# A change to a kernel

A Trainium2 kernel in raw Bass. Each change is traced through the code before it is run; then its result is given, and at the end why.

## The inputs

From the reference program:

~~~python
D_MODEL = 1024
BATCH = 1
SEQ = 512
DEPTH = 2
GRID_W = 64
CTX_LEN = 256
D_MIX = D_MODEL
BRANCH_W = D_MIX // 2
A_HEADS = 8
A_QK = BRANCH_W // (2 * A_HEADS)
A_V = 2 * A_QK
CONV_W = 3
C_HEADS = 8
C_HEAD_DIM = BRANCH_W // C_HEADS
NA_KH = 8
NA_KW = 16
D_GROUPS = 8
D_GROUP_W = BRANCH_W // D_GROUPS
Q_BLOCK = 128
ROPE_BASE = 10000.0
EPS = 1e-6
N_EVEN = (DEPTH + 1) // 2
N_ODD = DEPTH // 2
EVEN_IN = 8 * BRANCH_W
ODD_IN = 6 * BRANCH_W
N_MIXERS = 2
N_ATTN_LAYERS = (DEPTH + 1) // 2
N_SGU_LAYERS = DEPTH // 2
N_HEADS = 16
N_KV_HEADS = 4
HEAD_DIM = 64
Q_PER_KV = N_HEADS // N_KV_HEADS
WINDOW = 128
BLOCK = 128
Q_DIM = N_HEADS * HEAD_DIM
KV_DIM = N_KV_HEADS * HEAD_DIM
QKV_DIM = Q_DIM + 2 * KV_DIM
ALIBI_MAX_BIAS = 8.0
CHUNK = 128
SGU_HALF = 3 * D_MODEL
N_SGU_GROUPS = 8
SGU_GROUP_DIM = SGU_HALF // N_SGU_GROUPS
D_FF = 2816
CONV_WIDTH = 3
_drawn_inputs = setup_inputs
def setup_inputs(seed=0):
    out = dict(first_inputs(seed))
    for name, value in second_inputs(seed + 1).items():
        if name != "x":
            out[name + "_2"] = value
    return out
def setup_inputs(seed=0):
    import zlib
    import numpy as np
    out = dict(_drawn_inputs(seed))
    spreads = {}
    factors = {'lam_a': 8.0,
     'rpb_c': 6.061,
     'sgu_ln_g_2': 4.099,
     'sgu_ln_b_2': 8.0,
     'sgu_b_s_2': 2.931,
     'ffn_conv_b_2': 3.935}
    for name, (base, spread) in spreads.items():
        noise = np.random.default_rng([zlib.crc32(name.encode()), seed]).standard_normal(out[name].shape)
        drawn = base * np.exp(spread * noise) if base else spread * noise
        out[name] = __import__('jax').numpy.asarray(drawn.astype(out[name].dtype))
    for name, factor in factors.items():
        out[name] = (out[name] * factor).astype(out[name].dtype)
    return out
~~~

## The kernel

This version passes the check below. Parts that the changes do not touch are left out, as marked.

~~~python
import math
from contextlib import ExitStack
import numpy as np
import concourse.bass as bass
from concourse import mybir
from concourse.alu_op_type import AluOpType as ALU
ACT = mybir.ActivationFunctionType
AX = mybir.AxisListType.X
F32 = mybir.dt.float32
F32R = mybir.dt.float32r
ds = bass.ds
P = 128
# ... lines 13 to 15 left out
TA = TX + TC
# ... lines 17 to 30 left out
def _params():
    at = 0
    for name, n in (("b_mod", 48), ("pre", 16), ("post", 16), ("conv_b", 12), ("subln", 1),
# ... lines 34 to 36 left out
                    ("sinks", 16), ("lam", 128), ("pick", 2)):
# ... lines 38 to 53 left out
def build_kernel(nc, dram, out):
    with ExitStack() as ctx:
# ... lines 56 to 101 left out
        h1hi, h1lo = parts("h1hi", 0, [KT, TA]), parts("h1lo", 6144, [KT, TA])
        cx = place("ctx", 12288, [KT, TC])
        A0 = 14336
        eq, ek = place("eq", A0, [4, TA]), place("ek", A0 + 3072, [4, TA])
        ev = place("ev", A0 + 6144, [6, 512])
        hwide, esq = place("hwide", A0 + 3072, [4, 6, P]), place("esq", A0, [4, TA])
        eql, ekl = parts("eql", A0, [4, TA]), parts("ekl", A0 + 3072, [4, TA])
        ega, eob, eot = (place(k, A0 + 9216 + i * 3072, [4, TA]) for i, k in enumerate(("ega", "eob", "eot")))
# ... lines 110 to 124 left out
        ogn, ogd, oud, oot = (place(k, A0 + 8192 + i * 2048, [4, TX]) for i, k in enumerate(("ogn", "ogd", "oud", "oot")))
# ... lines 126 to 157 left out
        def staged(hp):
            return (est0[:, 0, :], est0[:, 1, :]) if hp == 0 else (eql[:, hp - 1, :], ekl[:, hp - 1, :])
# ... lines 160 to 174 left out
        mod_rows, mod_cols = sem("mod_rows"), sem("mod_cols")
# ... lines 176 to 179 left out
                 "mixpre1", "mixpost1", "ffnpre1", "ffnpost1"]
        NORM = {k: i for i, k in enumerate(NORMS)}
        BY_TILE = {"pre1": 0}
        ADDS = KT - 2
        ADDED = {k: 0 if k == "pre1" else KT - 1 if "pre" in k else ADDS for k in NORMS}
        CTX_SQ, CTX_ADD = KT, KT - 1
        ADD_AT = {k: sum(ADDED[j] for j in NORMS[:i]) for i, k in enumerate(NORMS)}
        n_sq = sem("norm_squares")
        n_acc = sem("norm_added")
        n_mm = sem("norm_summed")
        n_rt = sem("norm_root")
        n_tile = sem("norm_tile_summed")
        c_sq, c_acc, c_mm, c_rt = (sem(n) for n in ("ctx_squares", "ctx_added", "ctx_summed", "ctx_root"))
        c_full = sem("ctx_pre1_full")
        c_hi, c_ok = sem("ctx_pre1_hi"), {k: sem(f"ctx_{k}_done") for k in ("post0", "pre1")}
        rx_copied = sem("root_copied")
        out0_x = sem("out0_last_x")
        out_half = sem("out_last_half")
        cast_ahead = sem("second_panel_cast")
        n_full = {k: sem(f"{k}_full") for k in ("pre0", "pre1")}
        n_hi = {k: sem(f"{k}_hi") for k in NORMS if "pre" in k}
        n_ok = {k: sem(f"{k}_done") for k in NORMS if "pre" in k}
        n_post = sem("post_norm_done")
        POST = {k: KT * i for i, k in enumerate(k for k in NORMS if "post" in k)}
        e_free, zed, cb_in, sg_in, b_free = (sem(n) for n in ("e_free", "z_made", "cb_copied",
                                                              "gate_b_made", "b_made"))
        rot_mm, rot_done = sem("rotated"), sem("rope_done")
        mod_in, mod1_in, mod_used, late_in = ([sem(f"mod_in{i}") for i in range(6)], sem("mod1_in"),
# ... lines 208 to 214 stand in the diff
        o_free = sem("odd_free")
        fo = {k: sem(f"fourier_{k}") for k in ("const", "folded", "half", "copied", "full", "out")}
        y_free = sem("out_panels_free")
        Y_AT = {"out0": 0, "out1": 4, "wo": 8, "ffn0_out": 12, "sgu_out": 20, "ffn1_out": 28}
        v_free = sem("v_copied")
        alibi_ready, dist_in = sem("alibi_ready"), sem("dist_in")
        sa = {k: sem(f"swa_{k}") for k in ("scores", "negmax", "exp", "transposed", "copied", "copied_dve", "pv", "out",
                                           "hi", "lo", "k_hi", "k_lo", "v_prev", "inverse", "spread", "scaled",
                                           "mixed_hi", "mixed")}
        ff = {k: sem(f"ffn_{k}") for k in ("scaled", "tap", "taps", "gelu", "gated")}
        q_scaled, u_scaled = sem("qk_scaled"), sem("sgu_u_scaled")
        sg = {k: sem(f"sgu_{k}") for k in ("v", "moments", "root", "normed", "gelu", "gated",
                                           "rowsum", "ws", "rows_copied", "uhalf")}
        EVEN_UNITS = [(hp, t, a) for hp in range(4) for t in range(6) for a in range(2)]
        EVEN_MOVES = [2 if t < 4 else 1 for _, t, _ in EVEN_UNITS]
        moved = [sum(EVEN_MOVES[:u]) for u in range(len(EVEN_UNITS) + 1)]
        ROPE = [(side, j) for j in range(4) for side in range(2)]
        EV_BANK, OV_BANK = (0, 1, 4, 2, 3, 5), (0, 1, 2, 3, 4, 5)
        FOUR_BANK = (3, 4, 6, 7)
        WITH_PREV = [sum(1 for v in range(u) if v % 4) for u in range(17)]
        SWA_TILES = [u + WITH_PREV[u] for u in range(17)]
        block = ctx.enter_context(nc.Block())
        pick = par("pick", 0, 2)
        def mod_bank(layer, k):
            at = 256 * layer
            return ps[:, 6 if layer else 5 if k < 8 else 7, at:at + 256]
        @block.sync
        def _(sp):
            sp.dma_start(pc[:], dram["params"]).then_inc(params_in, 16)
            sp.dma_start(mats[:], dram["mats"]).then_inc(params_in, 16)
            sp.dma_start(x[:], dram["xT"]).then_inc(x_in, 16)
            sp.dma_start(cx[:], dram["ctxT"]).then_inc(ctx_in, 16)
            def load(phase, k, n):
                if n >= RING:
                    sp.wait_ge(panel_done, n - RING + 1)
                sp.dma_start(raw[:, n % RING, 0:WIDTH_OF[n]], dram[phase][k, :, :])\
                    .then_inc(raw_loaded[n % RING], 16)
            def load_mod0(i):
                sp.dma_start(mod_w[i // 4][:, 2 * (i % 4):2 * (i % 4) + 2, :],
                             dram["mod0"][2 * i:2 * i + 2, :, :].rearrange("k p n -> p k n")).then_inc(mod_in[i], 16)
            load("even", 0, 0)
            for i in range(4):
                load_mod0(i)
            load("even", 1, 1)
            sp.wait_ge(mod_used, 8)
            for i in range(4, 6):
                load_mod0(i)
            sp.dma_start(wave[:], dram["wave"]).then_inc(consts_in, 16)
            sp.dma_start(small[:], dram["dft64"]).then_inc(consts_in, 16)
            sp.dma_start(mask64[:], dram["mask64"]).then_inc(consts_in, 16)
            for e in range(2, 16):
                load("even", e, e)
                if e in MOD1_AFTER:
                    m = MOD1_AFTER.index(e)
                    if m:
                        sp.wait_ge(mod_used, 12 + m)
                    sp.dma_start(mraw[:], dram["mod1"][m, :, :]).then_inc(mod1_in, 16)
            def build_stack(hp):
                sp.wait_ge(ea["lo"], 2 * (hp + 1))
                if hp < 2:
                    sp.wait_ge(panel_done, 15 + hp)
                    sp.wait_ge(mod_used, 24)
                else:
                    sp.wait_ge(ea["scores"], 12 * (hp - 1))
                qhi, khi = staged(hp)
                for a in range(2):
                    q, k_high, k_low = stack(hp % 2, a)
                    for m in range(2):
                        rows = slice(64 * a + 32 * m, 64 * a + 32 * m + 32)
                        for part in range(2):
                            to = slice(64 * m + 32 * part, 64 * m + 32 * part + 32)
                            sp.dma_start(q[to, :].bitcast(F32), (qhi, eql[:, hp, :])[part][rows, :].bitcast(F32)).then_inc(ea["stack"], 16)
                            sp.dma_start(k_high[to, :].bitcast(F32), khi[rows, :].bitcast(F32)).then_inc(ea["stack"], 16)
                            sp.dma_start(k_low[to, :].bitcast(F32), ekl[rows, hp, :].bitcast(F32)).then_inc(ea["stack"], 16)
            for phase, count, width in PHASES[1:]:
                p0 = FIRST[phase]
                for k in range(count):
                    n = p0 + k
                    if (phase, k) == ("out0", 1):
                        for hp in range(4):
                            build_stack(hp)
                        sp.wait_ge(ea["scores"], 36)
                    elif (phase, k) == ("out0", 2):
                        sp.wait_ge(ea["scores"], 48)
                    elif (phase, k) == ("out1", 1):
                        sp.wait_ge(oa["scores"], 8)
                    elif (phase, k) == ("out1", 2):
                        sp.wait_ge(oa["scores"], 16)
                    elif (phase, k) == ("wo", 1):
                        sp.wait_ge(sa["scores"], 16)
                    load(phase, k, n)
                    if (phase, k) == ("out0", 2):
                        sp.dma_start(wst[:], dram["wsT"]).then_inc(late_in, 16)
                        sp.dma_start(bsb[:], dram["bs"]).then_inc(late_in, 16)
            for kt in range(KT):
                sp.wait_ge(n_post, POST["ffnpost1"] + kt + 1)
                sp.dma_start(out[:, kt, :], x[:, kt, :]).then_inc(out_done, 16)
            sp.wait_ge(out_done, 16 * KT)
        @block.tensor
        def _(pe):
# ... lines 315 to 328 left out
            def feature_panel(n, banks, cbank, hi, lo, kts=range(KT), between=None):
                pe.wait_ge(split_done, n + 1)
                for j in range(2):
                    if j and between is not None:
                        between()
                    for i, kt in enumerate(kts):
# ... lines 335 to 338 left out
            def paced_panel(n, banks, cbank, hi, lo, parts_made, kts=range(KT)):
                pe.wait_ge(split_done, n + 1)
                for i, kt in enumerate(kts):
# ... lines 342 to 346 left out
                if cbank is not None:
                    for i, kt in enumerate(kts):
# ... lines 349 to 383 left out
            def wide_second_half(n, banks, hi, lo):
                pe.wait_ge(split_done, n + 1)
                for t, bank in enumerate(banks):
# ... lines 387 to 405 left out
            def mod_columns(layer, k):
# ... lines 407 to 412 left out
                last.then_inc(mod_cols, 1)
# ... lines 414 to 418 left out
            def last_out_panel(n, banks, hi, lo, norm, kts=range(KT)):
                pe.wait_ge(split_done, n + 1)
                for j in range(2):
                    for i, kt in enumerate(kts):
# ... lines 423 to 446 left out
            def spread(key, tiles):
# ... lines 448 to 468 left out
            def first_panel(kts):
                for kt in kts:
                    pe.wait_ge(n_ok["pre0"], kt + 1)
                    x_part(0, 0, 0, kt, h1hi, h1lo, kt == 0, kt == KT - 1)
                    ctx_part(0, 4, 0, kt, h1hi, h1lo, kt == 0, kt == KT - 1)
                    x_part(0, 1, 1, kt, h1hi, h1lo, kt == 0, kt == KT - 1)
# ... lines 475 to 478 left out
            for g in range(4):
# ... lines 480 to 486 left out
                if g == 0:
                    spread("pre0", range(6))
# ... lines 489 to 494 left out
            for kt in range(KT):
                last = ctx_part(0, 4, 1, kt, h1hi, h1lo, kt == 0, kt == KT - 1)
            last.then_inc(panel_done, 1)
            def even_panel(e):
# ... lines 499 to 501 left out
                elif e >= 10:
                    pe.wait_ge((zed, b_free)[s], (e - 8) // 2)
                elif e in (2, 3):
                    pe.wait_ge(e_free, e - 1)
                if e == 4:
                    pe.wait_ge(split_done, e + 1)
                    for t in range(6):
                        if t in (0, 3):
                            pe.wait_ge(e_free, 3 + t // 3)
                        last = wide_tile(e, 0, EV_BANK[t], t, h1hi, h1lo)
                    last.then_inc(panel_done, 1)
                elif e == 5:
                    wide_second_half(e, EV_BANK, h1hi, h1lo)
                else:
                    feature_panel(e, (2 * s, 2 * s + 1), 4 + s, h1hi, h1lo)
# ... lines 517 to 521 left out
            for e in range(2, 16):
                if 4 <= e < 12:
# ... lines 524 to 527 left out
                    pe.matmul(ps[:, 7, :], rot, (eq, ek)[side][:, j, 0:TX], start=True, stop=True).then_inc(rot_mm, 1)
# ... lines 529 to 583 left out
            def even_transposes(u, kts, n):
                if n:
                    pe.wait_ge(ea["copied"], n)
                for i, kt in enumerate(kts):
# ... lines 588 to 590 left out
            pe.wait_ge(b_free, 4)
# ... lines 592 to 596 left out
            for u, (hp, t, a) in enumerate(EVEN_UNITS):
                if u < last_unit - 1:
                    even_scores(u + 2)
                if u:
                    even_transposes(u - 1, range(4, 6), moved[u] - 1)
                if u >= 3:
                    even_pv((u - 3) // 2, (u - 3) % 2)
                pe.wait_ge(ea["probs"], u + 1)
                if t < 4:
                    even_transposes(u, range(4), moved[u])
            even_pv((last_unit - 2) // 2, 1)
            even_transposes(last_unit, range(4, 6), moved[last_unit + 1] - 1)
            even_pv(last_unit // 2, 0)
            even_pv(last_unit // 2, 1)
            def head_sums(t):
                pe.wait_ge(ea["sq"], t + 1)
                for c in range(6):
                    last = pe.matmul(ps[:, 6, 16 * t + 2 * c:16 * t + 2 * c + 2], esq[:, t, c * P:(c + 1) * P],
                                     blk[:, 0:P:64], start=True, stop=True)
                last.then_inc(ea["sums"], 1)
            def head_spread(t):
                pe.wait_ge(ea["inverse"], t + 1)
                if t:
                    pe.wait_ge(ea["normed"], t)
                for c in range(6):
                    last = pe.matmul(ps[:, 6 + c // 4, c % 4 * P:c % 4 * P + P], hwide[:, t, c, :], ident,
                                     start=True, stop=True)
                last.then_inc(ea["spread"], 1)
            p0 = FIRST["out0"]
            kts0 = (4, 5, 6, 7, 0, 1, 2, 3)
            def out0_pair(i):
                kt = kts0[i]
# ... lines 629 to 635 stand in the diff
                        last = ctx_part(p0 + k, 4 + k, j, kt, h1hi, h1lo, i == 0 and j == 0, i == KT - 1,
                                        skip_group_check=True)
                    if i == KT - 1:
                        last.then_inc(panel_done, 1)
            out0_pair(0)
            for t in range(4):
                head_sums(t)
            out0_pair(1)
            pe.wait_ge(ea["out"], 8)
            for t in range(4):
                head_spread(t)
                out0_pair(2 + t)
            out0_pair(6)
            out0_pair(7)
            def out_projection(phase, norm, hi, lo, parts_made, kts=range(KT)):
                p0 = FIRST[phase]
                for k in range(4):
                    s = k % 2
                    if k >= 2:
                        pe.wait_ge(y_free, Y_AT[phase] + k - 1)
                        pe.wait_ge(n_sq, KT * NORM[norm] + 2 * (k - 1))
                    if k == 0:
                        paced_panel(p0, (0, 1), None, hi, lo, parts_made, kts)
                    elif k < 3:
                        feature_panel(p0 + k, (2 * s, 2 * s + 1), None, hi, lo, kts)
                    else:
                        last_out_panel(p0 + k, (2 * s, 2 * s + 1), hi, lo, norm, kts)
            pe.wait_ge(y_free, Y_AT["out0"] + 1)
            pe.wait_ge(n_sq, KT * NORM["post0"] + 2)
            pe.wait_ge(c_sq, CTX_SQ + 2)
            feature_panel(p0 + 2, (0, 1), 4, h1hi, h1lo, kts0)
# ... lines 667 to 670 left out
            for j in range(2):
                for i, kt in enumerate(kts0):
                    last = x_part(p0 + 3, 2 + j, j, kt, h1hi, h1lo, i == 0, i == KT - 1)
            last.then_inc(out0_x, 1)
            for i, kt in enumerate(kts0):
                ctx_part(p0 + 3, 5, 0, kt, h1hi, h1lo, i == 0, i == KT - 1)
            acc_sums("post0")
            last_sums("post0")
            for i, kt in enumerate(kts0):
                last = ctx_part(p0 + 3, 5, 1, kt, h1hi, h1lo, i == 0, i == KT - 1)
            last.then_inc(panel_done, 1)
            spread("post0", range(4))
            ctx_sums(0)
            sums_by_tile("pre1", range(4))
            spread("pre1", range(4))
            p0 = FIRST["odd"]
            paced_pair(p0, h1hi, h1lo, n_ok["pre1"])
            ctx_spread(0)
            feature_panel(p0 + 2, (4, 5), None, h1hi, h1lo)
            pe.wait_ge(o_free, 1)
            feature_panel(p0 + 3, (0, 1), None, h1hi, h1lo)
            ctx_sums(1)
            pe.wait_ge(o_free, 2)
            feature_panel(p0 + 4, (2, 3), None, h1hi, h1lo, between=lambda: ctx_spread(1))
            pe.wait_ge(o_free, 3)
            feature_panel(p0 + 5, (4, 5), None, h1hi, h1lo)
            pe.wait_ge(o_free, 5)
            pe.wait_ge(c_ok["pre1"], KT)
            feature_panel(p0 + 6, (0, 1), 2, h1hi, h1lo)
            pe.wait_ge(o_free, 6)
            feature_panel(p0 + 7, (4, 5), 3, h1hi, h1lo)
            pe.wait_ge(split_done, p0 + 9)
            for t in range(6):
                if t in (0, 3):
                    pe.wait_ge(o_free, 7 + t // 3)
                last = wide_tile(p0 + 8, 0, OV_BANK[t], t, h1hi, h1lo)
            last.then_inc(panel_done, 1)
            wide_second_half(p0 + 9, OV_BANK, h1hi, h1lo)
            feature_panel(p0 + 10, (6, 7), None, h1hi, h1lo)
# ... lines 710 to 720 left out
            feature_panel(p0 + 11, (0, 1), None, h1hi, h1lo)
# ... lines 722 to 728 left out
            for f in range(4):
# ... lines 730 to 738 left out
                pe.matmul(ps[:, b, 0:257], fourx[0:1, f * P:f * P + P], dft_mid, start=False, stop=True)\
                    .then_inc(fo["full"], 1)
# ... lines 741 to 791 left out
            def odd_spread(hp):
                pe.wait_ge(oa["inverse"], hp + 1)
# ... lines 794 to 799 left out
                last.then_inc(oa["spread"], 1)
# ... lines 801 to 822 left out
            for i, kt in enumerate(kts1):
                if i == 2:
                    pe.wait_ge(oa["normed"], 1)
                    odd_spread(3)
                pe.wait_ge(oa["mixed_d"] if i < 4 else oa["mixed"], i % 4 + 1)
# ... lines 828 to 832 left out
            pe.wait_ge(oa["normed"], 4)
# ... lines 834 to 839 left out
            spread("post1", range(4))
# ... lines 841 to 843 left out
            feature_panel(p0 + 2, (4, 5), None, h2hi, h2lo, between=lambda: spread("mixpre0", range(4)))
# ... lines 845 to 891 left out
            def swa_spread(u):
                pe.wait_ge(sa["inverse"], u + 1)
# ... lines 894 to 901 left out
                last.then_inc(sa["spread"], 1)
# ... lines 903 to 915 left out
            out_projection("wo", "mixpost0", h2hi, h2lo, sa["mixed"])
            last_sums("mixpost0")
            spread("mixpost0", range(4))
            def ffn(layer):
# ... lines 920 to 922 left out
                feature_panel(p0 + 2, (4, 5), None, h2hi, h2lo,
                              between=lambda: spread(f"ffnpre{layer}", range(4)))
# ... lines 925 to 930 left out
            def long_out(phase, norm, kts, gated, made=0):
# ... lines 932 to 949 left out
                spread(norm, range(4))
# ... lines 951 to 964 left out
            spread("mixpre1", range(4))
# ... lines 966 to 983 left out
            for k in range(12):
# ... lines 985 to 990 left out
                if k == 0:
                    pe.wait_ge(sg["normed"], 4)
# ... lines 993 to 1004 left out
        def _(act):
# ... lines 1006 to 1037 left out
            def hi_parts(key, hi, layer):
                for kt in range(KT):
                    full = sq[kt % 2]
                    act.wait_ge(n_full[key], kt + 1)
                    copy(hi[:, kt, 0:TX], full[:, 0:TX], bias=modc[layer][:, kt, 0:1]).then_inc(n_hi[key], 1)
# ... lines 1043 to 1051 left out
            def mod_row(layer, k):
                n = 12 * layer + k
                act.wait_ge(mod_used, n + 1)
                if n >= 2:
                    act.wait_ge(mod_cols, n - 1)
# ... lines 1057 to 1074 left out
            for kt in range(KT):
                full = sq[kt % 2]
                act.wait_ge(n_full["pre0"], 2 * (kt + 1))
                copy(h1hi[:, kt, TX:TA], full[:, TX:TA], bias=modc[0][:, kt, 1:2]).then_inc(n_hi["pre0"], 1)
                copy(h1hi[:, kt, 0:TX], full[:, 0:TX], bias=modc[0][:, kt, 0:1]).then_inc(n_hi["pre0"], 1)
# ... lines 1080 to 1088 left out
            for e in range(8):
# ... lines 1090 to 1104 left out
                else:
                    dst = (eq, ek, None, ega)[e // 2][:, 2 * s:2 * s + 2, :]
# ... lines 1107 to 1115 left out
            def even_hi(hp):
                if hp:
                    act.wait_ge(ea["stack"], 384 * hp)
                for hi, full in zip(staged(hp), (eq, ek)):
                    copy(hi, full[:, hp, :]).then_inc(ea["hi"], 1)
            for j in range(4):
                e = 8 + 2 * j
                act.wait_ge(panel_done, e + 1)
                step(copy(eob[:, j, TX:TA], ps[:, 4, 0:TC]))
                tell(copy(eob[:, j, 0:TX], ps[:, 0, :]), cb_in, j + 1)
# ... lines 1126 to 1131 left out
                if j:
                    act.wait_ge(b_free, j)
# ... lines 1134 to 1139 left out
            act.wait_ge(ea["lam"], 1)
            tell(copy(lam4[:, 0:2], lam4[:, 0:2], ACT.Exp), ea["lam_exp"], 1)
# ... lines 1142 to 1170 left out
            for u, (hp, t, a) in enumerate(EVEN_UNITS):
# ... lines 1172 to 1232 left out
            hi_parts("pre1", h1hi, 1)
# ... lines 1234 to 1262 left out
            for kt in range(KT):
                act.wait_ge(c_full, kt + 1)
                copy(h1hi[:, kt, TX:TA], sq[kt % 2][:, TX:TA], bias=modc[1][:, kt, 1:2]).then_inc(c_hi, 1)
# ... lines 1266 to 1292 left out
            for f in range(4):
                act.wait_ge(fo["full"], f + 1)
# ... lines 1295 to 1316 left out
            for p in range(16):
# ... lines 1318 to 1327 left out
                if 4 <= p < 8:
                    f = p - 4
                    copy(o1hi[:, 4 + f, :], ogd[:, f, :]).then_inc(oa["mixed_hi"], 1)
            for hp in range(4):
                act.wait_ge(oa["normed"], hp + 1)
                copy(o1hi[:, hp, :], oot[:, hp, :]).then_inc(oa["mixed_hi"], 1)
# ... lines 1334 to 1369 left out
            def swa_hi(g):
                act.wait_ge(sa["scaled"], 4 * (g + 1))
                for t in range(2 * g, 2 * g + 2):
                    copy(h2hi[:, t, :], so[:, t, :]).then_inc(sa["mixed_hi"], 1)
# ... lines 1374 to 1437 left out
        def _(dve):
# ... lines 1439 to 1446 left out
            def split_at(n):
                if n < N_PANELS:
# ... lines 1449 to 1451 left out
                    tell(dve.tensor_tensor(wlo[:, slot, 0:width].bitcast(F32R), raw[:, slot, 0:width],
                                           whi[:, slot, 0:width], ALU.subtract), split_done, n + 1)
# ... lines 1454 to 1462 left out
            def split_tensor(hi, lo, at, full, done=None, value=None):
                step(dve.tensor_copy(hi[at], full))
                ins = dve.tensor_tensor(lo[at], full, hi[at].bitcast(F32), ALU.subtract)
                tell(ins, done, value) if done is not None else step(ins)
# ... lines 1467 to 1472 left out
            def pre_norm(key, hi, lo, mul, shift):
                dve.wait_ge(n_mm, 2 * NORM[key] + 2)
                def low(kt):
                    full = sq[kt % 2]
                    dve.wait_ge(n_hi[key], kt + 1)
                    dve.scalar_tensor_tensor(out=lo[:, kt, 0:TX], in0=full[:, 0:TX], scalar=shift(kt, 0),
                                             in1=hi[:, kt, 0:TX].bitcast(F32), op0=ALU.add, op1=ALU.subtract)\
                        .then_inc(n_ok[key], 1)
                for kt in range(KT):
                    full = sq[kt % 2]
                    if kt >= 2:
                        dve.wait_ge(n_ok[key], kt - 1)
                    dve.scalar_tensor_tensor(out=full[:, 0:TX], in0=x[:, kt, :], scalar=mul(kt, 0), in1=rx,
# ... lines 1486 to 1490 left out
            def ctx_pre_norm(hi, lo, mul, shift):
                dve.wait_ge(c_mm, 4)
                def low(kt):
                    dve.wait_ge(c_hi, kt + 1)
                    dve.scalar_tensor_tensor(out=lo[:, kt, TX:TA], in0=sq[kt % 2][:, TX:TA], scalar=shift(kt),
                                             in1=hi[:, kt, TX:TA].bitcast(F32), op0=ALU.add, op1=ALU.subtract)\
# ... lines 1497 to 1506 left out
            def normed(key, y, kt, mul):
# ... lines 1508 to 1510 left out
            def post_norm(key, y, copied, mul):
# ... lines 1512 to 1514 left out
                for kt in range(KT):
                    normed(key, y, kt, mul)
            def post_then_scaled(post, y, copied, mul, pre, gain):
                def low(kt):
                    dve.wait_ge(n_hi[pre], kt + 1)
                    dve.scalar_tensor_tensor(out=h2lo[:, kt, :], in0=x[:, kt, :], scalar=gain(kt),
                                             in1=h2hi[:, kt, :].bitcast(F32), op0=ALU.mult, op1=ALU.subtract)\
# ... lines 1522 to 1525 left out
                for kt in range(KT):
                    normed(post, y, kt, mul)
# ... lines 1528 to 1548 left out
            tell(dve.tensor_tensor(wlo[:, 0, :].bitcast(F32R), raw[:, 0, :], whi[:, 0, :], ALU.subtract), split_done, 1)
# ... lines 1550 to 1563 left out
            def modulation_pair(g):
                dve.wait_ge(mod_cols, 2 * g + 2)
# ... lines 1566 to 1573 left out
            def first_low(kt):
                full = sq[kt % 2]
                dve.wait_ge(n_hi["pre0"], 2 * (kt + 1))
                step(dve.scalar_tensor_tensor(out=h1lo[:, kt, TX:TA], in0=full[:, TX:TA], scalar=modc[0][:, kt, 1:2],
                                              in1=h1hi[:, kt, TX:TA].bitcast(F32), op0=ALU.add, op1=ALU.subtract))
                tell(dve.scalar_tensor_tensor(out=h1lo[:, kt, 0:TX], in0=full[:, 0:TX], scalar=modc[0][:, kt, 0:1],
                                              in1=h1hi[:, kt, 0:TX].bitcast(F32), op0=ALU.add, op1=ALU.subtract),
                     n_ok["pre0"], kt + 1)
            for g in range(4):
                modulation_pair(g)
                if g == 0:
                    dve.wait_ge(n_mm, 2)
                for kt in range(2 * g, 2 * g + 2):
                    full = sq[kt % 2]
                    dve.scalar_tensor_tensor(out=full[:, TX:TA], in0=cx[:, kt, :], scalar=amul[:, kt, 1:2], in1=rc0,
                                             op0=ALU.mult, op1=ALU.mult).then_inc(n_full["pre0"], 1)
                    dve.scalar_tensor_tensor(out=full[:, 0:TX], in0=x[:, kt, :], scalar=amul[:, kt, 0:1], in1=rx,
                                             op0=ALU.mult, op1=ALU.mult).then_inc(n_full["pre0"], 1)
                for kt in range(2 * g, 2 * g + 2):
                    first_low(kt)
            dve.wait_ge(cast_ahead, 1)
            tell(dve.tensor_tensor(wlo[:, 1, :].bitcast(F32R), raw[:, 1, :], whi[:, 1, :], ALU.subtract), split_done, 2)
            for n in range(2, 4):
                split_at(n)
            dve.wait_ge(mod_cols, 12)
            modulation(0, 16, 24, 5)
            output_scale(0)
            dve.wait_ge(consts_in, 48)
            def rope(n):
                side, j = ROPE[n]
                src, tmp = (eq, ek)[side][:, j, 0:TX], acc[:, 0:TX]
                dve.wait_ge(rot_mm, n + 1)
# ... lines 1606 to 1616 stand in the diff
                split_at(n)
            step(dve.memset(zpad[:, 0:771], 0.0))
            rope(3)
            for j in range(4):
                if j < 2:
                    rope(4 + 2 * j)
                split_at(9 + 2 * j)
                dve.wait_ge(cb_in, j + 1)
                step(dve.tensor_tensor(zpad[:, 514:770], eob[:, j, TX:TA], ps[:, 4, TC:2 * TC], ALU.mult))
                tell(dve.tensor_tensor(zpad[:, 1:513], eob[:, j, 0:TX], ps[:, 1, :], ALU.mult), zed, j + 1)
                if j < 2:
                    rope(5 + 2 * j)
                if j < 3:
                    split_at(10 + 2 * j)
                cw = [par("conv_b", 4 * tap_i + j) for tap_i in range(3)]
                step(dve.tensor_scalar(ycv[:, 0:769], zpad[:, 1:770], cw[1], None, ALU.mult))
                for a in (0, 2):
                    step(dve.scalar_tensor_tensor(out=ycv[:, 0:769], in0=zpad[:, a:a + 769], scalar=cw[a],
                                                  in1=ycv[:, 0:769], op0=ALU.mult, op1=ALU.add))
                if j == 3:
# ... lines 1637 to 1644 stand in the diff
                step(dve.tensor_tensor(eob[:, j, TX:TA], sgb[:, TX:TA], ycv[:, 513:769], ALU.mult))
                tell(dve.tensor_tensor(eob[:, j, 0:TX], sgb[:, 0:TX], ycv[:, 0:512], ALU.mult), b_free, j + 1)
            dve.wait_ge(ea["lam_exp"], 1)
            step(dve.tensor_tensor(lam4[:, 2:3], lam4[:, 1:2], lam4[:, 0:1], ALU.subtract))
            step(dve.tensor_scalar(lam4[:, 3:4], lam4[:, 2:3], -LAM0, None, ALU.add))
            def even_max(u):
                b, o = 3 * (u % 2), 2 * (u % 4)
                dve.wait_ge(ea["scores"], u + 1)
                if EVEN_UNITS[u][1] < 4:
                    scr = ps[:, b:b + 3, :].rearrange("p b n -> p (b n)").rearrange("p (m n) -> p m n", m=2)
                else:
                    scr = ps[:, b:b + 2, 0:TC]
                dve.tensor_reduce(stat[:, o:o + 2], scr, AX, ALU.max, negate=True).then_inc(ea["negmax"], 1)
            def gated_head(t):
                step(dve.scalar_tensor_tensor(out=ega[:, t, :], in0=eot[:, t, :], scalar=subl[:, 0:1], in1=ega[:, t, :],
                                              op0=ALU.mult, op1=ALU.mult))
            even_max(0)
            even_max(1)
            dve.wait_ge(mod_cols, 24)
            modulation(1, 0, 24, 7)
            for u, (hp, t, a) in enumerate(EVEN_UNITS):
                n = TA if t < 4 else TC
                i = u % 4
                dve.wait_ge(ea["exp"], 2 * u + 2)
                step(dve.reciprocal(stat[:, 12 + i:13 + i], stat[:, 8 + i:9 + i]))
                step(dve.scalar_tensor_tensor(out=stat[:, 16 + i:17 + i], in0=stat[:, 32 + u:33 + u], scalar=lam4[:, 3:4],
                                              in1=stat[:, 12 + i:13 + i], op0=ALU.mult, op1=ALU.mult))
                p = prob[u % 3]
                dve.scalar_tensor_tensor(out=p[:, 0, 0:n], in0=p[:, 1, 0:n], scalar=stat[:, 16 + i:17 + i],
# ... lines 1674 to 1686 stand in the diff
                                          op0=ALU.mult, op1=ALU.mult))
            dve.wait_ge(ea["out"], 8)
            gated_head(3)
            dve.wait_ge(ea["sums"], 4)
            hroot = stat[:, 32:80].rearrange("p (t c a) -> p t c a", t=4, a=2)
            tell(dve.tensor_tensor(stat[:, 32:80].rearrange("p (t n) -> p t n", n=12),
                                   ps[:, 6, 0:64].rearrange("p (t n) -> p t n", n=16)[:, :, 0:12],
                                   stat[:, 32:80].rearrange("p (t n) -> p t n", n=12), ALU.add), ea["var"], 1)
            dve.wait_ge(ea["root"], 1)
            step(dve.reciprocal(stat[:, 32:80], stat[:, 32:80]))
            for t in range(4):
                dve.tensor_copy(hwide[:, t, :, :].rearrange("p c (a n) -> p c a n", a=2),
                                hroot[:, t, :, :].unsqueeze(3).broadcast_to([P, 6, 2, 64])).then_inc(ea["inverse"], 1)
            for t in range(4):
                dve.wait_ge(ea["spread"], t + 1)
# ... lines 1702 to 1708 stand in the diff
                for kt in ((), (1,), (2, 3), (4, 5))[k]:
                    add_square("post0", kt)
                    add_ctx_square(0, kt)
            add_square("post0", 6)
            norm_inverse("post0")
            dve.wait_ge(y_free, Y_AT["out0"] + 4)
            dve.wait_ge(n_mm, 2 * NORM["post0"] + 2)
            for kt in range(KT):
                normed("post0", y1, kt, lambda kt: gmul[:, kt, 0:1])
                if kt == 0:
                    add_ctx_square(0, 6)
            input_scale(1)
            norm_inverse("pre1")
            pre_norm("pre1", h1hi, h1lo, lambda kt, c: amul[:, kt, c:c + 1],
                     lambda kt, c: modc[1][:, kt, c:c + 1])
            p0 = FIRST["odd"]
            split_at(p0 + 2)
            ctx_inverse(0)
            dve.wait_ge(c_mm, 2)
            for kt in range(KT):
                step(dve.scalar_tensor_tensor(out=y1c[:, kt, :], in0=y1c[:, kt, :], scalar=gmul[:, kt, 1:2],
                                              in1=rc, op0=ALU.mult, op1=ALU.mult))
                tell(dve.tensor_tensor(cx[:, kt, :], cx[:, kt, :], y1c[:, kt, :], ALU.add), c_ok["post0"], kt + 1)
                if kt >= 2:
                    add_ctx_square(1, kt - 1)
                if kt == 4:
                    split_at(p0 + 3)
            output_scale(1)
# ... lines 1737 to 1739 left out
            ctx_pre_norm(h1hi, h1lo, lambda kt: amul[:, kt, 1:2], lambda kt: modc[1][:, kt, 1:2])
# ... lines 1741 to 1745 left out
            dve.tensor_tensor(fold[:, :, 257:512], oud[:, :, 1:256], mirrored, ALU.subtract).then_inc(fo["folded"], 1)
# ... lines 1747 to 1750 left out
            def odd_lo(hp):
                slot, at = OSTK[hp // 2], hp % 2 * TA
                for i, (lo, full, hi, n) in enumerate(((oql, oq, whi, TX), (okl, ok, wlo, TA))):
                    dve.wait_ge(oa["hi"], 2 * hp + i + 1)
                    dve.tensor_tensor(lo[:, hp, :], full[:, hp, :], hi[:, slot, at:at + n], ALU.subtract)\
# ... lines 1756 to 1759 left out
            for f in range(4):
                b = FOUR_BANK[f]
                dve.wait_ge(fo["full"], f + 1)
# ... lines 1763 to 1765 left out
                step(dve.tensor_tensor(both[:, 257:512], cosines[:, 255:0:-1], both[:, 257:512], ALU.subtract))
# ... lines 1767 to 1787 left out
            def odd_head_out(hp):
                dve.wait_ge(oa["exp"], 8 * hp + 8)
                tell(dve.reciprocal(stat[:, 32 + 8 * hp:40 + 8 * hp], stat[:, 32 + 8 * hp:40 + 8 * hp]), oa["inverse"], hp + 1)
                dve.wait_ge(oa["pv"], 4 * hp + 4)
                tell(dve.tensor_tensor(oot[:, hp, :], ps[:, 7, :], ogn[:, hp, :], ALU.mult), oa["out"], hp + 1)
            def odd_normed(hp):
                dve.wait_ge(oa["spread"], hp + 1)
                tell(dve.tensor_tensor(oot[:, hp, :], oot[:, hp, :], ps[:, (0, 1, 2, 0)[hp], :], ALU.mult), oa["normed"], hp + 1)
            def odd_low(hp):
                dve.wait_ge(oa["mixed_hi"], hp + 5)
                dve.tensor_tensor(o1lo[:, hp, :], oot[:, hp, :], o1hi[:, hp, :].bitcast(F32), ALU.subtract)\
                    .then_inc(oa["mixed"], 1)
# ... lines 1800 to 1836 left out
            def query_low(k):
                for j in range(2 * k, 2 * k + 2):
                    dve.wait_ge(sa["hi"], j + 1)
                    dve.scalar_tensor_tensor(out=sql[:, j, :], in0=sq8[:, j, :], scalar=par("b_qkv", j),
                                             in1=sqh[:, j, :].bitcast(F32), op0=ALU.add, op1=ALU.subtract)\
# ... lines 1842 to 1852 left out
            for g in range(4):
                dve.wait_ge(sa["k_hi"], g + 1)
                dve.tensor_tensor(skl[:, g, :], skd[:, g, :], whi[:, SSTK[0], g * TX:g * TX + TX], ALU.subtract)\
# ... lines 1856 to 1874 left out
            def swa_inverse(u):
                o = 4 * (u % 4)
                dve.wait_ge(sa["exp"], 4 * (u + 1))
                dve.reciprocal(stat[:, 32 + o:36 + o], stat[:, 16 + o:20 + o]).then_inc(sa["inverse"], 1)
            def swa_scaled(u):
# ... lines 1880 to 1882 left out
                dve.wait_ge(sa["spread"], u + 1)
                dve.tensor_tensor(o, o, ps[:, 7, u % 2 * 256:u % 2 * 256 + 256].rearrange("p (j n) -> p j n", j=2), ALU.mult)\
                    .then_inc(sa["scaled"], 1)
            def swa_low(g):
                for t in range(2 * g, 2 * g + 2):
                    dve.wait_ge(sa["mixed_hi"], t + 1)
                    dve.tensor_tensor(h2lo[:, t, :], so[:, t, :], h2hi[:, t, :].bitcast(F32), ALU.subtract)\
                        .then_inc(sa["mixed"], 1)
# ... lines 1891 to 1912 left out
            def ffn(layer, post, y, copied, mul):
# ... lines 1914 to 1921 left out
                def gate(n):
# ... lines 1923 to 1925 left out
                    split_tensor(mhi, mlo, np.s_[:, n, :], gu[s][:, 0, :], ff["gated"], c0 + n + 1)
# ... lines 1927 to 1970 left out
            for c in range(4):
                tell(dve.tensor_scalar(vtok[:, :, c, :], vtok[:, :, c, :], stat[:, 16 + 2 * c:17 + 2 * c],
                                         stat[:, 12 + c:13 + c], ALU.subtract, ALU.mult), sg["normed"], c + 1)
# ... lines 1974 to 1977 left out
            def mix(k):
                s = k % 2
                for j in range(2):
                    dt = 2 * k + j
                    g = dt // 3
                    base = small[:, 0:P]
                    step(dve.scalar_tensor_tensor(out=base, in0=wave[:, g // 4, g % 4 * P:g % 4 * P + P],
                                                  scalar=par("ln_b", dt), in1=bsb[:, g, :], op0=ALU.mult, op1=ALU.add))
                    if j == 0:
                        dve.wait_ge(sg["uhalf"], k + 1)
                        dve.wait_ge(sg["gelu"], k + 1)
                    mixed = ps[:, 4 + 2 * s + j, :].rearrange("p (c n) -> p c n", c=4)
                    step(dve.scalar_tensor_tensor(out=mixed, in0=mixed, scalar=par("ln_g", dt),
                                                  in1=base.unsqueeze(1).broadcast_to([P, 4, P]),
                                                  op0=ALU.mult, op1=ALU.add))
                    step(dve.tensor_tensor(ug[s][:, j, :], ug[s][:, j, :], ps[:, 4 + 2 * s + j, :], ALU.mult))
                    split_tensor(mhi, mlo, np.s_[:, dt, :], ug[s][:, j, :], sg["gated"], dt + 1)
            for k in range(12):
                split_at(p0 + k + 2)
                dve.wait_ge(panel_done, p0 + k + 1)
                if k >= 2:
                    dve.wait_ge(sg["gated"], 2 * (k - 1))
                tell(dve.tensor_tensor(ug[k % 2], ps[:, 2 * (k % 2):2 * (k % 2) + 2, :],
                                       rxs[:].unsqueeze(1).broadcast_to([P, 2, TX]), ALU.mult), u_scaled, k + 1)
                if k:
                    mix(k - 1)
            mix(11)
            long_splits("sgu_out", "mixpost1")
            ffn(1, "mixpost1", y2, "sgu_out", lambda kt: par("mix_post", 8 + kt))
# ... lines 2007 to 2012 stand in the diff
            def lo_part(done, count, hi, full, out):
                pool.tensor_tensor(out.bitcast(F32R), full, hi, ALU.subtract).then_inc(done, 1)
                pool.wait_ge(done, count)
            pool.wait_ge(sg["ws"], 1)
            pool.wait_ge(consts_in, 48)
            def masked_bias(hp):
                pool.wait_ge(oa["bias_in"], 16 * (hp + 1))
                v = bias_t[hp % 2].rearrange("p a r n -> p (a r) n")
                pool.tensor_tensor(v, mask64[:].unsqueeze(1).broadcast_to([P, 30, 64]), v, ALU.subtract)\
                    .then_inc(oa["bias"], 1)
                pool.wait_ge(oa["bias"], hp + 1)
            for hp in range(4):
                masked_bias(hp)
                if hp == 2:
                    pool.wait_ge(fo["out"], 4)
                    for f in range(4):
                        pool.wait_ge(oa["mixed_hi"], f + 1)
                        pool.tensor_tensor(o1lo[:, 4 + f, :], ogd[:, f, :], o1hi[:, 4 + f, :].bitcast(F32), ALU.subtract)\
                            .then_inc(oa["mixed_d"], 1)
            pool.wait_ge(n_ok["mixpre0"], KT)
            pool.wait_ge(dist_in, 16)
            for n in range(N_HEADS):
                slope = 2.0 ** (-8.0 * (n // 4 * 4 + SWA_ORDER[n % 4] + 1) / N_HEADS)
                pool.tensor_scalar(alibi[:, n, :], small[:, :], slope, None, ALU.mult).then_inc(alibi_ready, 1)
            pool.wait_ge(alibi_ready, N_HEADS)
            pool.wait_ge(v_free, 4)
            pool.tensor_copy(svp[:], sv[:, 0:3, :]).then_inc(sa["v_prev"], 1)
            pool.wait_ge(sa["v_prev"], 1)
# ... lines 2041 to 2100 left out
def kernel(**inputs):
# ... lines 2102 to 2104 left out
    params = dict(
# ... lines 2106 to 2114 left out
        b_v=_every(g["attn_b_qkv_2"][0, 1280:]), sinks=_every(g["attn_sinks_2"].reshape(KV_HEADS, 4)[:, SWA_ORDER]), lam=_every(g["lam_a"]),
# ... lines 2116 to 2153 left out
~~~

## The check

Each version is built for the chip and then run in the instruction-level simulator with its race detector on. The run must end, and the outputs must be finite and agree with the reference within bounds. A version can fail by a data race, a semaphore race, a deadlock, NaN or inf, wrong values, a read of memory that it has not written, or a refusal by the build. The simulator fills memory that was never written with NaN and refuses most reads of bytes that still belong to an earlier tile.

## Change 1, to the kernel above

~~~diff
--- before.py
+++ after.py
@@ -208,7 +208,7 @@
                                                 sem("mod_used"), sem("late_in"))
         ea = {k: sem(f"even_{k}") for k in ("scores", "negmax", "exp", "probs", "transposed",
                                             "stack", "bank_shared", "copied", "pv", "out", "hi", "lo", "sq", "sums", "var", "root",
-                                            "inverse", "spread", "normed", "mixed", "lam", "lam_exp")}
+                                            "inverse", "spread", "normed", "mixed", "mixed_hi", "mixed_a", "lam", "lam_exp")}
         oa = {k: sem(f"odd_{k}") for k in ("scores", "negmax", "exp", "transposed", "bank_shared",
                                            "copied", "copied_dve", "pv", "out", "hi", "lo", "bias_in", "bias",
                                            "inverse", "spread", "normed", "mixed_hi", "mixed_d", "mixed")}
@@ -629,7 +629,7 @@
                 if i == 0:
                     pe.wait_ge(split_done, p0 + 2)
                     pe.wait_ge(ea["exp"], 96)
-                pe.wait_ge(ea["mixed"], i + 1)
+                pe.wait_ge(ea["mixed"] if i < 4 else ea["mixed_a"], i % 4 + 1)
                 for k in range(2):
                     for j in range(2):
                         x_part(p0 + k, 2 * k + j, j, kt, h1hi, h1lo, i == 0, i == KT - 1)
@@ -1606,11 +1606,6 @@
                 step(dve.tensor_tensor(tmp, ps[:, 7, :], wave[:, 1, :], ALU.mult))
                 step(dve.tensor_tensor(src, src, wave[:, 0, :], ALU.mult))
                 tell(dve.tensor_tensor(src, src, tmp, ALU.add), rot_done, n + 1)
-            def even_lo(hp):
-                for i, (lo, full, hi) in enumerate(zip((eql, ekl), (eq, ek), staged(hp))):
-                    dve.wait_ge(ea["hi"], 2 * hp + i + 1)
-                    dve.tensor_tensor(lo[:, hp, :], full[:, hp, :], hi.bitcast(F32), ALU.subtract)\
-                        .then_inc(ea["lo"], 1)
             for n in range(4, 9):
                 if n >= 6:
                     rope(n - 6)
@@ -1637,8 +1632,6 @@
                     lamp = par("lam", 0, 128).rearrange("p (a b n) -> p a b n", a=2, b=2)
                     step(dve.tensor_tensor(lam_t[:].rearrange("p (a n) -> p a n", a=2), lamp[:, :, 0, :], lamp[:, :, 1, :], ALU.mult))
                     tell(dve.tensor_reduce(lam4[:, 0:2], lam_t[:].rearrange("p (a n) -> p a n", a=2), AX, ALU.add), ea["lam"], 1)
-                if j == 2:
-                    even_lo(0)
                 dve.wait_ge(sg_in, j + 1)
                 step(dve.tensor_tensor(sgb[:, TX:TA], sgb[:, TX:TA], ps[:, 5, 0:TC], ALU.mult))
                 step(dve.tensor_tensor(sgb[:, 0:TX], sgb[:, 0:TX], ps[:, 2, :], ALU.mult))
@@ -1674,13 +1667,9 @@
                                          in1=p[:, 0, 0:n], op0=ALU.mult, op1=ALU.add).then_inc(ea["probs"], 1)
                 if u + 2 < len(EVEN_UNITS):
                     even_max(u + 2)
-                if (t, a) == (0, 1) and hp < 3:
-                    even_lo(hp + 1)
                 if (t, a) == (3, 0) and hp:
                     dve.wait_ge(ea["out"], 2 * hp)
                     gated_head(hp - 1)
-                if (t, a) == (4, 1):
-                    split_tensor(h1hi, h1lo, np.s_[:, 4 + hp, :], eob[:, hp, :], ea["mixed"], hp + 1)
                 if u in (20, 42):
                     split_at(FIRST["out0"] + (u == 42))
             step(dve.scalar_tensor_tensor(out=stat[:, 32:80], in0=stat[:, 32:80], scalar=64 * EPS, in1=stat[:, 32:80],
@@ -1702,7 +1691,7 @@
                 tell(dve.tensor_tensor(ega[:, t, :], ega[:, t, :],
                                        ps[:, 6:8, :].rearrange("p b n -> p (b n)")[:, 0:TA], ALU.mult),
                      ea["normed"], t + 1)
-                split_tensor(h1hi, h1lo, np.s_[:, t, :], ega[:, t, :], ea["mixed"], t + 5)
+                split_tensor(h1hi, h1lo, np.s_[:, t, :], ega[:, t, :], ea["mixed_a"], t + 1)
             p0 = FIRST["out0"]
             for k in range(4):
                 split_at(p0 + k + 2)
@@ -2007,6 +1996,23 @@
             post_norm("ffnpost1", y2, "ffn1_out", lambda kt: par("ffn_post", 8 + kt))
         @block.gpsimd
         def _(pool):
+            def even_lo(hp):
+                for i, (lo, full, hi) in enumerate(zip((eql, ekl), (eq, ek), staged(hp))):
+                    pool.wait_ge(ea["hi"], 2 * hp + i + 1)
+                    pool.tensor_tensor(lo[:, hp, :], full[:, hp, :], hi.bitcast(F32), ALU.subtract)\
+                        .then_inc(ea["lo"], 1)
+            def gated_split(hp):
+                if hp == 0:
+                    pool.wait_ge(b_free, 4)
+                pool.tensor_copy(h1hi[:, 4 + hp, :], eob[:, hp, :]).then_inc(ea["mixed_hi"], 1)
+                pool.wait_ge(ea["mixed_hi"], hp + 1)
+                pool.tensor_tensor(h1lo[:, 4 + hp, :], eob[:, hp, :], h1hi[:, 4 + hp, :].bitcast(F32), ALU.subtract)\
+                    .then_inc(ea["mixed"], 1)
+            for hp in range(4):
+                even_lo(hp)
+                if hp:
+                    gated_split(hp - 1)
+            gated_split(3)
             pool.wait_ge(late_in, 32)
             pool.affine_select(out=wst[:], in_=wst[:], compare_op=ALU.is_ge, fill=0.0, base=0,
                                pattern=[[0, SG_GROUPS], [1, P]], channel_multiplier=-1).then_inc(sg["ws"], 1)
~~~

### Trace

1. Hunks in order.
   - Names: `ea` gains `mixed_hi` and `mixed_a`.
   - PE `out0_pair`: waits `mixed` for i 0..3 and `mixed_a` for i 4..7.
   - DVE: the definition of `even_lo` goes.
   - DVE branch loop: the call `even_lo(0)` at j == 2 goes.
   - DVE attention loop: `even_lo(hp + 1)` at (t, a) == (0, 1) goes, and so does the split of `eob[:, hp, :]` into `h1hi`/`h1lo[:, 4 + hp, :]`.
   - DVE head loop: its split now counts `mixed_a` from 1 to 4.
   - Pool: gains `even_lo` and `gated_split` ahead of its old first wait, `late_in` 32.

2. Counts. Pool raises `ea["mixed"]` once per `gated_split`, reaching 4. DVE raises `mixed_a` to t + 1, reaching 4. PE reads `kts0 = (4, 5, 6, 7, 0, 1, 2, 3)`. At i = 0 it takes kt 4 on mixed >= 1, and at i = 3 kt 7 on mixed >= 4. At i = 4 it takes kt 0 on mixed_a >= 1, and at i = 7 kt 3 on mixed_a >= 4. Had both engines raised one semaphore, a wait could be met by the wrong one; the new name prevents that. `lo` gets 2 per hp from Pool alone, so `sp.wait_ge(ea["lo"], 2 * (hp + 1))` sees 2, 4, 6, 8.

3. Can a later `lo` or `mixed` increment fill an earlier count? For `lo`, hp = 1 needs `hi` >= 3. ScalarE makes that only after `ea["stack"]` >= 384, and the stack DMAs need lo >= 2. For `mixed`, all increments come from Pool. The Trainium skill's page on PSUM says the GpSimd queue is strict FIFO, while its GPSIMD page warns that cores may enter the next instruction early. An instruction completes only when all eight cores are done, and no core reaches a later share before its earlier one. The semaphore therefore counts whole instructions in order.

4. `even_lo` on Pool, operands. `eql, ekl = parts("eql", A0, ...)` lies on `eq` at A0, and `ekl` on `ek` at A0 + 3072. The subtraction is thus in place: full and lo share bytes element for element. For hp = 0, hi comes from `est0`. For hp = 1 it is `eql[:, 0, :]`, and for hp = 3 `eql[:, 2, :]`. All are SBUF. The old Pool code already writes float32r through a subtract into `o1lo`, so that operand form builds.

5. Does Pool see finished `eq` and `ek`? ScalarE's copy into hi reads the same full slice and then raises `hi`; Pool waits 2 * hp + i + 1. The roped values therefore precede Pool through ScalarE, provided ScalarE itself is ordered after them. For hp = 0 that order lies in ScalarE's omitted lines and is unchanged. For hp = 1, the old chain also passed through DVE: `even_lo(0)` at j = 2 stood after ropes 4 to 7, and its `lo` gated the stack. Is a rope order lost? `build_stack(0)` still waits panel_done 15. ScalarE's branch loop contains `act.wait_ge(b_free, j)`, and at j = 3 b_free 3 follows rope 7. The later copies of hp 1..3 in ScalarE's stream remain covered.

6. Overwrites. ScalarE writes hi(1) into `eql[:, 0, :]` only after stack 384. That count takes 24 DMAs of 16, issued after lo = 2. This orders Pool's write of lo(0) and SP's read of it before the overwrite. The middle case, hi(2) on `eql[:, 1, :]`, needs stack 768 and hence lo 4. `est0` is read by Pool and then by the stack DMAs, so any sound reuse already had to wait for those DMAs.

7. Deadlock. Pool runs lo0, lo1, split0, lo2, split1, lo3, split2, split3. lo1 waits hi 4, which waits stack 384, which waits lo 2, panel_done 15 and mod_used 24. None of these needs `mixed`. lo3 waits hi 8, then stack 1152, then lo 6 and scores 12 for `build_stack(2)`. Scores, exp and probs do not wait on `mixed`. `late_in` follows scores 48 on SP, so placing `sg["ws"]` after the splits delays nothing that was available earlier. No cycle appears in the printed lines.

8. `gated_split(0)` runs earlier than its DVE form did, which was at (4, 1) of hp 0. Could PE still be reading `h1hi[:, 4, :]` for panel 15? Pool waits `b_free` 4. DVE raises this after `sg_in` 4 and after reading banks 2 and 5, which panel 15 fills (s = 1: banks 2, 3 and 5). The unseen ScalarE lines hold the exact panel wait for `sg_in`. A panel raises `panel_done` on its end, and its consumers need that full result. PE's next h1 use is `out0_pair`.

9. Is `eob` complete? For j = 3 the context product is a `step`, then the x product tells b_free 4. Slots 0..2 were told earlier on the same engine. Later splits inherit this wait by Pool order. Nothing printed overwrites `eob` before the odd phase, whose `oud` begins at A0 + 12288; PE has waited mixed 4 long before.

10. Might an attention buffer alias h1 slots 4..7 in the time gained? split3 may now run during hp 2 or 3, where DVE wrote slot 7 only at u = 45. The placements of `prob`, the transposed probabilities and `stack` are left out. Against an overlap: buffers needed throughout, such as `prob`, cannot cover slot 4, which was already overwritten at u = 9. `build_stack(0)` waits only panel_done 15, so stack 0 cannot lie on h1 while panel 15 still reads it. `load` waits scores 36 and 48 before the next weight panels, which points to ring space. Stack 1 over slot 7 is not excluded by a printed line.

11. Pool neighbours. `tensor_copy` to `h1hi` raises `mixed_hi`, and `pool.wait_ge(ea["mixed_hi"], hp + 1)` precedes the subtract that reads it. This is the semaphore the skill's GPSIMD page asks for; the partitions are each core's own in any case. lo and split touch different buffers. The copy casts fp32 to float32r, as DVE's did; the Trainium skill does not say how Pool rounds it.

12. Waits removed from DVE. The `hi` waits went with the reads of hi. DVE's remaining work in the loop on `stat`, `prob`, `ega` and `eot` is each time behind `exp`, `out` or `scores`. `gated_head` uses `ega`, not `eob`. Later `hwide` lies on `ek`: DVE writes it after ea["out"] 8, which needs all scores, so all stacks and so lo 8. The order with Pool holds.

13. Weighing. No printed line gives a certain fault. The riskiest new access is Pool's early write of `h1hi[:, 4 + hp, :]`, closed for PE's reads by `pool.wait_ge(b_free, 4)`. What remains is an unseen aliasing of slots 5 to 7, which would show as a data race. The forecast is a pass.

Verdict before the run: it passes the check (chance of passing: 75 in 100).

### Result

The version failed with a data race.

~~~text
RaceCondition: Single-core race (core 0)
WRITE(esb3_132) without proper synchronization with prior op READ(rows_76) which is PE instruction #1776, but this WRITE is only synchronized with PE instructions through #1775. The current op is SDMA packets on HWDGE queue of SP (qSPDynamicHW) engines 0,1,2,3,4,5,6,7,8,9,10,11,12,13,14,15 (#80 on engine 0).
Prior Instruction I-2541 :  PE Matmult wait:S[mod_rows]>=24 out=[dt.float32@ps_set+3180:[[4096, 128], [1, 2]]] in=[dt.float32@pc_set+815:[[817, 128], [1, 2]], dt.float32@rows_76_set+256:[[512, 128], [1, 128]]] start_tensor_calc=True stop_tensor_calc=True tile_size=(128, 128) tile_position=(0, 0) 
Current Instruction I-251 :  SP DMACopy out=[dt.float32@esb3_132_set:[[768, 32], [1, 768]]] in=[dt.float32@ekl_65_set+197376:[[3072, 32], [1, 768]]] queue=qSPDynamicHW mode=Copy oob_is_err=True cce_op=AluOpType.bypass single_packet=False ant_dge_precooked=False  update:S[even_stack]+=16
~~~

## Trying a fix

The message sets SP's DMA of `ekl` into `esb3` against PE matmul #1776, which reads `rows` behind mod_rows >= 24; the DMA is ordered only after PE #1775. Source offset 197376 is 64 * 3072 + 768: row 64, slot 1, hence `build_stack(1)` at a = 1, m = 0. `mod_used` 24 lets ScalarE make the last row, but PE reads that row afterwards and reports through `mod_cols`. Formerly `lo` 4 came from DVE at u = 1, behind `dve.wait_ge(mod_cols, 24)`, all `b_free` tells and probs 2. Moving `even_lo(hp + 1)` to Pool cut that order. SP must regain it for stack 1. `probs` 2 carries it in one wait; making stack 0 wait there would deadlock, since the scores behind probs need stack 0.

~~~diff
--- before.py
+++ after.py
@@ -275,4 +275,6 @@
                     sp.wait_ge(panel_done, 15 + hp)
                     sp.wait_ge(mod_used, 24)
+                    if hp:
+                        sp.wait_ge(ea["probs"], 2)
                 else:
                     sp.wait_ge(ea["scores"], 12 * (hp - 1))
~~~

DVE raises probs 2 after its waits for `mod_cols` 24 and exp 4 and after `b_free` 4, so stack 1 again follows PE's last read of `rows` and DVE's branch work. The old `lo` 4 already came after probs 2, so no new cycle should arise; DVE's increments of `probs` are ordered. What remains is a race hidden behind this one, likely between Pool's early splits or in-place subtractions and left-out lines. A pass is the likelier outcome. Chance of passing: 80 in 100.

The patched version passed the check.

The run confirms that `probs` 2 on the second stack closes the race, in the simulator only, as no chip was used. The patch cures the fault but adds more order than the reported race needs: DVE's wait on `mod_cols` 24 is the missing link, while `probs` 2 also brings DVE's work on the first two units. The patch holds the second stack's copies until the first two units have raised `probs`, as the kernel before the change did. The moved work stays on Pool.

## Why change 1 failed

The rule: a DMA into reused memory needs an order after the last reader's completion, and `mod_used` does not report that read; `mod_cols` does. Before the change DVE's program order supplied it through `lo`. The source alone also fits `k_high` of `build_stack(2)`, but its wait on scores 12 follows `mod_cols` 24 through `probs`. A chip has the same unordered overwrite: the DMA could corrupt modulation columns, although the timing may spare it.

The trace in hindsight. Step 12 went wrong. It listed "The `hi` waits went with the reads of hi" and asked what DVE still needs, but never what `lo` had carried from DVE's earlier waits.

Step 7 used `mod_used` 24 only to look for a cycle. Its presence in `build_stack` hints that stack memory is shared with modulation memory. Step 5 did ask which order `lo` had carried, but only for the ropes.

Step 10 looked for stack 1 over `h1` slot 7, a different overlap that the message does not report; the patched version shows no such race in the simulator. Step 13 then went wrong in taking an aliasing of the `h1` slots for all that remained; the lost order of the stack DMAs after `mod_cols` 24 was left out of the weighing. The exact placement of `rows` under the stack and most of `mod_columns` are not printed, so the printed lines alone did not make the fault certain, yet they did show the lost edge.

To carry over. When a semaphore's producer moves to another engine, list every wait and every access that stood before it on the old engine, and check each consumer of that semaphore, DMAs into reused memory above all, for an order it got only through that queue.
